# A change to a kernel

A Trainium2 kernel in raw Bass. Each change is traced through the code before it is run; then its result is given, and at the end why.

## The inputs

From the reference program:

~~~python
D_MODEL = 1024
BATCH = 1
SEQ = 256
DEPTH = 1
N_MEM = 256
GDN_HEADS = 4
GDN_DK = 128
GDN_DV = 128
GDN_CONV = 4
GDN_CHUNK = 64
DIFF_HEADS = 4
DIFF_DQK = 64
DIFF_DV = 2 * DIFF_DQK
Q_BLOCK = 128
XA_HEADS = 4
XA_DH = D_MODEL // XA_HEADS
N_EXPERTS = 32
TOP_K = 4
D_FF = D_MODEL
SWIGLU_ALPHA = 1.702
SWIGLU_LIMIT = 7.0
MOE_BLOCK = 128
LN_EPS = 1e-5
RMS_EPS = 1e-6
DEEPNORM_ALPHA = (2 * DEPTH) ** 0.25
DEEPNORM_BETA = (8 * DEPTH) ** -0.25
GDN_QK_W = GDN_HEADS * GDN_DK
GDN_V_W = GDN_HEADS * GDN_DV
DIFF_QK_W = DIFF_HEADS * 2 * DIFF_DQK
DIFF_V_W = DIFF_HEADS * DIFF_DV
MIX_WIDTH = GDN_V_W + DIFF_V_W
IN_SIZES = (GDN_QK_W, GDN_QK_W, GDN_V_W, GDN_V_W, GDN_HEADS, GDN_HEADS, DIFF_QK_W, DIFF_QK_W, DIFF_V_W)
IN_COLS = sum(IN_SIZES)
kernel_name = 'hybrid_gdn_diffattn_memxattn_moe_deepnorm'
~~~

The reference program's inputs, by name, type and shape:

~~~text
x: float32 [1, 256, 1024]
mem: float32 [1, 256, 1024]
w_in: float32 [1, 1024, 3592]
gdn_conv_w: float32 [1, 4, 1, 1536]
gdn_a_log: float32 [1, 4]
gdn_dt_bias: float32 [1, 4]
gdn_norm_w: float32 [1, 128]
diff_lq1: float32 [1, 64]
diff_lk1: float32 [1, 64]
diff_lq2: float32 [1, 64]
diff_lk2: float32 [1, 64]
diff_norm_w: float32 [1, 128]
w_out: float32 [1, 1024, 1024]
ln1_g: float32 [1, 1024]
ln1_b: float32 [1, 1024]
xa_wq: float32 [1, 1024, 1024]
xa_wk: float32 [1, 1024, 1024]
xa_wv: float32 [1, 1024, 1024]
xa_wo: float32 [1, 1024, 1024]
ln2_g: float32 [1, 1024]
ln2_b: float32 [1, 1024]
router_w: float32 [1, 1024, 32]
router_b: float32 [1, 32]
exp_w_gate: float32 [1, 32, 1024, 1024]
exp_b_gate: float32 [1, 32, 1024]
exp_w_up: float32 [1, 32, 1024, 1024]
exp_b_up: float32 [1, 32, 1024]
exp_w_down: float32 [1, 32, 1024, 1024]
exp_b_down: float32 [1, 32, 1024]
ln3_g: float32 [1, 1024]
ln3_b: float32 [1, 1024]
~~~

## The kernel

This version passes the check below. Parts that the changes do not touch are left out, as marked.

~~~python
from contextlib import ExitStack
import numpy as np
import concourse.bass as bass
from concourse import mybir
F32 = mybir.dt.float32
I32 = mybir.dt.int32
ALU = mybir.AluOpType
ACT = mybir.ActivationFunctionType
AX_X = mybir.AxisListType.X
P = 128
D_MODEL = 1024
SEQ = 256
TB = SEQ // P
KC = D_MODEL // P
HALF = D_MODEL // 2
# ... lines 16 to 18 left out
RMS_EPS = 1e-6
HEADS = 4
GDN_DK = 128
GDN_TAPS = 4
CONV_CHUNKS = 12
# ... lines 24 to 29 stand in the diff
XA_SCALE = 256 ** -0.5
NEG = -3.0e38
N_EXPERTS = 32
TOP_K = 4
CAP = 64
MAX_BLOCKS = N_EXPERTS + SEQ * TOP_K // CAP
# ... lines 36 to 45 stand in the diff
    out = np.zeros((P, K_END), np.float32)
    out[:, K_ID:K_ID + P] = r == c
    out[:, K_UT:K_UT + P] = r <= c
    out[:, K_US:K_US + P] = r < c
    out[:, K_ONE:K_ONE + P] = 1.0
    future = np.where(c > r, NEG, 0.0)
    out[:, K_CM:K_CM + P] = future
    out[:, K_CM + 2 * P:K_CM + 3 * P] = future
# ... lines 54 to 71 stand in the diff
    u += [(f"qk{i}", "A") for i in range(4)] + [(f"v{i}", "A") for i in range(2)]
    u += [("z0", "A"), ("gcum", "D"), ("R0", "D"), ("R1", "D"), ("z1", "A")]
# ... lines 74 to 89 stand in the diff
    u += [("xs3", "D"), ("vm2", "A"), ("pT0", "A"), ("pT1", "A"), ("vm3", "A"), ("pT2", "A"), ("oT0", "A"), ("oT1", "A")]
    u += [("pT3", "A"), ("oT2", "A"), ("oT3", "A")]
    u += [("wo0", "D"), ("wo1", "D"), ("wo2", "D"), ("x2T0", "A"), ("x2T1", "A"), ("wo3", "D"), ("bT", "A")]
    u += [("x2T2", "A"), ("x2T3", "D"), ("router", "D")] + [(f"acc{i}", "kept") for i in range(4)]
    u += [("pos", "D"), ("GT", "A"), ("xg0", "A"), ("cum", "D"), ("xgT0", "D"), ("etab", "D")]
    return u
UNITS = unit_table()
UNIT_AT = {name: i for i, (name, _) in enumerate(UNITS)}
N_UNITS = len(UNITS)
LAST_USE = {"cum": "router", "xgT0": "pos", "etab": "GT"}
def bank_at(name):
    return UNIT_AT[LAST_USE.get(name, name)] % 8
def before_in_bank(name):
    return LAST_USE[name] if name in LAST_USE else UNITS[UNIT_AT[name] - 8][0]
def emptied(name):
    at = UNIT_AT[name]
    engine = UNITS[at][1]
    return engine, sum(e == engine for _, e in UNITS[:at + 1])
# ... lines 108 to 115 left out
SLOTS = 6
G0, U0, G1, U1, D0, D1 = range(6)
ROLE_INPUT = ["exp_w_gate", "exp_w_up", "exp_w_gate", "exp_w_up", "exp_w_down", "exp_w_down"]
ROLE_SLOT = [(N_ATT + r) % SLOTS for r in range(SLOTS)]
SLOT_COLS = 4 * D_MODEL
ROLE_EARLIER = [sum(i % SLOTS == s for i in range(N_ATT)) for s in ROLE_SLOT]
def trunk_kernel(nc, d, out):
    ctx = ExitStack()
    with ctx:
        def sb(name, cols, dt=F32, rows=P):
            return ctx.enter_context(nc.sbuf_tensor(name, [rows, cols], dt))
        def sem(name):
            return ctx.enter_context(nc.semaphore(name))
# ... lines 129 to 155 left out
        mem3 = mem_mem[:, :].rearrange("p (b n) -> p b n", b=TB)
        memT = memT_mem[:, :].rearrange("p (k t) -> p k t", k=KC)
        cin = conv_in[:, :].rearrange("p (c t) -> p c t", c=CONV_CHUNKS)
        cout = conv_out[:, :].rearrange("p (c t) -> p c t", c=CONV_CHUNKS)
        qn, kn, vT = cout[:, 0:4, :], cout[:, 4:8, :], cout[:, 8:12, :]
        def pairs(mem, at, n=PAIRS):
            return mem[:, at:at + n * P].rearrange("p (g s) -> p g s", g=n)
        Dm, DT, L = pairs(conv_in, 0), pairs(conv_in, 1024), pairs(conv_in, 2048)
        X, XT, u_sb = Dm, DT, L
        wT, S_sb = pairs(conv_in, 0, 4), pairs(conv_in, 512, 4)
        BT = pairs(conv_out, 2048)
        LT, M1, AT, kbg, vbeta = pairs(lt_mem, 0), pairs(m1_mem, 0), pairs(at_mem, 0), pairs(kv_mem, 0), pairs(kv_mem, 1024)
        ktail, qd = pairs(tail_mem, 0, 4), pairs(tail_mem, 512, 4)
        gB, diff, vnew = M1, LT, pairs(lt_mem, 0, 4)
# ... lines 170 to 172 left out
        dqk3 = dqk[:, :].rearrange("p (k t) -> p k t", k=KC)
        dv3 = dv[:, :].rearrange("p (b n) -> p b n", b=TB)
        km3 = km[:, :].rearrange("p (k t) -> p k t", k=KC)
# ... lines 176 to 178 left out
        o_flat = m1_mem
        od_sb = conv_out[:, 2048:3072]
        xp = kv_mem[:, :].rearrange("p (h b m) -> p h b m", h=4, b=TB)
        pT = mem_mem[:, :].rearrange("p (h m t) -> p h m t", h=4, m=TB)
        oT = conv_in[:, 0:2048].rearrange("p (k t) -> p k t", k=KC)
        ident = kst[:, K_ID:K_ID + P]
        upper = kst[:, K_UT:K_UT + P]
        strict = kst[:, K_US:K_US + P]
# ... lines 187 to 194 stand in the diff
        at = [0]
        def take(n):
            at[0] += n
            return small[:, at[0] - n:at[0]]
        columns = take(80)
# ... lines 200 to 231 left out
        def tile_b(v, n, k):
            return v.unsqueeze(1).broadcast_to([P, n, k])
# ... lines 234 to 263 left out
        unit_filled = sem("unit_filled")
        act_emptied = sem("act_emptied")
        dve_emptied = sem("dve_emptied")
# ... lines 267 to 269 left out
        ld_x, ld_const, ld_lev, ld_mem, ld_vec, ld_ba = (sem(n) for n in ("ld_x", "ld_const", "ld_lev", "ld_mem", "ld_vec", "ld_ba"))
# ... lines 271 to 280 left out
        gate_step = sem("gate_step")
        qk_normed = sem("qk_normed")
        dec_in, dec_exp, dec_ready = sem("dec_in"), sem("dec_exp"), sem("dec_ready")
        qd_in, qd_exp = sem("qd_in"), sem("qd_exp")
        l2_exp = sem("l2_exp")
# ... lines 286 to 291 stand in the diff
        vnew_ready = sem("vnew_ready")
        lam_in, lam_exp = sem("lam_in"), sem("lam_exp")
        sm_in, sm_exp = sem("sm_in"), sem("sm_exp")
        a_ready = sem("a_ready")
        mix_ready = sem("mix_ready")
# ... lines 297 to 317 left out
        def wait_emptied(eng, name):
            engine, count = emptied(name)
            eng.wait_ge(act_emptied if engine == "A" else dve_emptied, count)
        block = ctx.enter_context(nc.Block())
        @block.sync
        def _(sp):
# ... lines 324 to 328 left out
            for i, (name, col, cols, half) in enumerate(ATTENTION_LOADS):
                if i >= SLOTS:
                    sp.wait_ge(ring_used, i - SLOTS + 1)
                src = d[name][0, :, col:col + cols].rearrange("(k p) n -> p k n", p=P)
                if half is None:
                    dst = ring[:, (i % SLOTS) * 4096:(i % SLOTS + 1) * 4096].rearrange("p (k n) -> p k n", k=KC)
                else:
                    dst, src = slots[i % SLOTS], src[:, 4 * half:4 * half + 4, :]
                sp.dma_start(dst, src).then_inc(ring_full[i % SLOTS], 16)
            def load_role(role, e, odd, ahead=0):
                w = d[ROLE_INPUT[role]][0, ahead:].rearrange("e (h p j) n -> e h p (j n)", h=2, j=4)
                h = (0, 0, 1, 1, 0, 1)[role]
                at = weights_at(role, odd)
                dst = main[:, at:at + SLOT_COLS]
                src = w[bass.ds(e, 1), h, :, :].rearrange("e p n -> p (e n)")
                sp.dma_start(dst, src).then_inc(odd_full[role] if odd else ring_full[ROLE_SLOT[role]], 16)
# ... lines 345 to 349 left out
            sp.wait_ge(unit_filled, UNIT_AT["xs3"] + 1)
# ... lines 351 to 353 left out
            sp.wait_ge(unit_filled, UNIT_AT["oT3"] + 1)
# ... lines 355 to 358 left out
            sp.wait_ge(unit_filled, UNIT_AT["router"] + 1)
# ... lines 360 to 365 left out
            def load_expert(e, ahead, odd):
                done = blocks_through(e, ahead - 2)
                sp.wait_ge(gu0_used, done)
                load_role(G0, e, odd, ahead)
                load_role(U0, e, odd, ahead)
                sp.wait_ge(gu_done, done * 2)
                load_role(G1, e, odd, ahead)
                load_role(U1, e, odd, ahead)
                sp.wait_ge(d0_used, done)
                load_role(D0, e, odd, ahead)
                sp.wait_ge(y_done, done)
# ... lines 377 to 389 left out
        def _(pool):
# ... lines 391 to 396 left out
                                   ALU.mult).then_inc(sq_ready, 1)
            pool.wait_ge(dec_exp, 1)
            pool.affine_select(out=Dm, in_=Dm, pattern=[[0, PAIRS], [-1, P]], compare_op=ALU.is_gt, fill=0.0,
                               base=0, channel_multiplier=1).then_inc(dec_ready, 1)
# ... lines 401 to 414 stand in the diff
                pool.tensor_tensor(BT, LT, tile_b(levT[level], PAIRS, P), ALU.mult).then_inc(bt_ready, 1)
            def root(i, v):
                pool.wait_ge(var_in, i + 1)
                pool.tensor_tensor(v, v, minus_half[:, 0:v.shape[1]], ALU.pow).then_inc(var_out, 1)
# ... lines 419 to 423 left out
            for i, name in enumerate(("x1T3", "x2T3")):
                root(4 + 2 * i, rstd)
                root(5 + 2 * i, rstd)
                pool.wait_ge(unit_filled, UNIT_AT[name] + 1)
# ... lines 428 to 431 left out
            pool.sem_inc(y_copied, 1)
            pool.sem_inc(gselT_ready, 1)
# ... lines 434 to 438 left out
        def _(act):
            act.dma_start(kst[:, :], d["consts"][:, 0:N_CONST]).then_inc(ld_const, 16)
            act.dma_start(columns_raw[0:48, :], d["gdn_conv_w"][0].rearrange("t o (c p) -> (t o c) p", p=P)).then_inc(ld_cols, 16)
            for i, name in enumerate(("ln1_g", "ln1_b", "ln2_g", "ln2_b")):
                act.dma_start(columns_raw[48 + 8 * i:56 + 8 * i, :], d[name][0].rearrange("(k p) -> k p", p=P)).then_inc(ld_cols, 16)
            for i, name in enumerate(["diff_lq1", "diff_lk1", "diff_lq2", "diff_lk2"]):
                act.dma_start(lam_raw[:, 64 * i:64 * i + 64], d[name][0:1, :].partition_broadcast(P)).then_inc(ld_vec, 16)
# ... lines 446 to 452 stand in the diff
                act.dma_start(ln_b, d[name + "_b"][0:1, :].partition_broadcast(P)).then_inc(ld_ln, 16)
            def filled(name):
                act.wait_ge(unit_filled, UNIT_AT[name] + 1)
                return bank(name)
            def empty(name, dst, src=None, func=ACT.Copy, **kw):
                ps = filled(name)
                act.activation(dst, ps[:, :] if src is None else src(ps), func, **kw).then_inc(act_emptied, 1)
            def as3(n):
                return lambda ps: ps[:, :].rearrange("p (g s) -> p g s", g=n)
# ... lines 462 to 472 left out
            empty("qk0", cin[:, 0:2, PAD:], as3(2))
            empty("qk1", cin[:, 2:4, PAD:], as3(2))
            silu(0)
            empty("qk2", cin[:, 4:6, PAD:], as3(2))
            silu(1)
            empty("qk3", cin[:, 6:8, PAD:], as3(2))
            silu(2)
            empty("v0", cin[:, 8:10, PAD:], as3(2))
            silu(3)
            empty("v1", cin[:, 10:12, PAD:], as3(2))
            silu(4)
            empty("z0", sz3[:, 0, :], func=ACT.Silu)
            silu(5)
            empty("z1", sz3[:, 1, :], func=ACT.Silu)
            for i in range(4):
                empty(f"ss{i}", sq_mem[:, 512 * i:512 * (i + 1)], func=ACT.Ln, bias=eps_rms)
# ... lines 489 to 502 left out
            act.wait_ge(dec_in, 3)
            act.activation(DT, DT, ACT.Exp).then_inc(dec_exp, 1)
            empty("dqk0", dqk3[:, 0:2, :], as3(2))
            empty("dqk1", dqk3[:, 2:4, :], as3(2))
# ... lines 507 to 512 stand in the diff
                empty(f"vm{i}", vm3[:, i // 2, (i % 2) * HALF:(i % 2 + 1) * HALF])
            def empty_T(name, i, dst, gains=None):
                ps = filled(f"{name}{i}")
                tok = slice((i // 2) * P, (i // 2 + 1) * P)
                if gains is None:
                    act.activation(dst[:, 4 * (i % 2):4 * (i % 2) + 4, tok], as3(4)(ps), ACT.Copy).then_inc(act_emptied, 1)
                    return
                for j in range(4):
                    k = 4 * (i % 2) + j
                    last = act.activation(dst[:, k, tok], ps[:, j * P:(j + 1) * P], ACT.Identity,
                                          scale=gains[0][:, k:k + 1], bias=gains[1][:, k:k + 1])
                last.then_inc(act_emptied, 1)
            def diff_exp(h, c):
                i = 2 * h + c
                act.wait_ge(sm_in, i + 1)
                for q, (a, b) in enumerate(((0, P), (P, 3 * P))):
                    act.activation(dp[h % 2][:, c, a:b], dp[h % 2][:, c, a:b], ACT.Exp, scale=DIFF_SCALE,
                                   bias=stat_nb[:, 4 * (h % 2) + 2 * c + q:4 * (h % 2) + 2 * c + q + 1],
                                   accum_out=stat_l[:, 4 * (h % 2) + 2 * c + q:4 * (h % 2) + 2 * c + q + 1]).then_inc(sm_exp, 1)
            def empty_aT(h):
                empty(f"aT{h}", aT[:, h, :], lambda ps: ps[:, 0:384])
            def empty_head_out(name, dst, i, b, col):
                ps = filled(name)
                for h in range(HEADS):
# ... lines 537 to 568 stand in the diff
            empty_head_out("OD0", od_sb[:, 0:512], 2, 0, 512)
            empty_head_out("OD1", od_sb[:, 512:1024], 3, 1, 512)
            empty_vm(1)
            act.wait_ge(mix_ready, 2)
            for w, n in enumerate(["exp_b_gate", "exp_b_up"]):
                act.dma_start(m1_mem[0:2 * N_EXPERTS, HALF * w:HALF * (w + 1)],
                              d[n][0].rearrange("e (f c) -> (e f) c", f=2)).then_inc(ld_bias, 16)
            empty_T("mixT", 0, xT)
            empty_T("mixT", 2, xT)
            for i in range(3):
                empty_T("x1T", i, xT, (gcol1, bcol1))
# ... lines 580 to 585 left out
            def empty_pT(h):
                empty(f"pT{h}", pT[:, h, :, :], as3(2))
            def empty_oT(h):
                empty(f"oT{h}", oT[:, 2 * h:2 * h + 2, :], as3(2))
            empty("xq0", dqk3[:, 0:2, :], as3(2))
            empty("xq1", dqk3[:, 2:4, :], as3(2))
            cross_exp(0)
            empty("xq2", dqk3[:, 4:6, :], as3(2))
            cross_exp(1)
            empty("xq3", dqk3[:, 6:8, :], as3(2))
# ... lines 596 to 640 left out
        def _(pe):
# ... lines 642 to 646 left out
            def need(*names):
                for name in names:
                    wait_emptied(pe, name)
            def arrived(i):
                pe.wait_ge(ring_full[i % SLOTS], 16 * (i // SLOTS + 1))
            dv_w = ring[:, 0:4096].rearrange("p (k n) -> p k n", k=KC)
            def transpose_block(name, src, chunks):
                ps = begin(name)
                for j, c in enumerate(chunks):
                    last = pe.transpose(ps[:, j * P:(j + 1) * P], src[:, c * P:(c + 1) * P], ident)
                last.then_inc(unit_filled, 1)
            def channel_major(name, w, chunks, src):
# ... lines 659 to 663 left out
                last.then_inc(unit_filled, 1)
            def token_major(name, srcT, b, w, col, parts=()):
# ... lines 666 to 671 left out
                last.then_inc(unit_filled, 1)
            def through(*loads):
                return lambda k: slots[loads[k // 4] % SLOTS][:, k % 4, :]
            def used_up(n, after):
                pe.wait_ge(unit_filled, UNIT_AT[after] + 1)
                pe.sem_inc(ring_used, n)
# ... lines 678 to 688 left out
            last.then_inc(unit_filled, 1)
# ... lines 690 to 697 left out
            pe.transpose(ps[:, 0:80], columns_raw, ident[0:80, 0:80]).then_inc(unit_filled, 1)
            arrived(1)
            for i in range(4):
# ... lines 701 to 706 left out
                last.then_inc(unit_filled, 1)
# ... lines 708 to 715 left out
            pe.matmul(ps[:, 0:PAIRS], upper, g_log, start=True, stop=True).then_inc(unit_filled, 1)
            for g in range(TB):
# ... lines 718 to 720 left out
                last.then_inc(unit_filled, 1)
            token_major("z1", xT, 1, through(2, 3), 512)
            for i in range(4):
                pe.wait_ge(sq_ready, i + 1)
                ps = begin(f"ss{i}")
                pe.matmul(ps[:, :], ones, sq_mem[:, 512 * i:512 * (i + 1)], start=True, stop=True).then_inc(unit_filled, 1)
            arrived(4)
            arrived(5)
            def dqk_unit(i):
                channel_major(f"dqk{i}", through(4, 5), (2 * i, 2 * i + 1), xT)
            def dv_unit(b):
                token_major(f"dv{b}", xT, b, lambda k: dv_w[:, k, :], 0)
            def km_unit(i):
                channel_major(f"km{i}", through(7, 8), (2 * i, 2 * i + 1), memT)
            def vm_unit(i):
                token_major(f"vm{i}", memT, i // 2, through(11, 12), (i % 2) * HALF)
            def per_head(name, product):
                ps = begin(name)
                for h in range(HEADS):
                    last = product(ps[:, h * P:(h + 1) * P], h)
                last.then_inc(unit_filled, 1)
            dqk_unit(0)
            used_up(2, "z1")
            pe.wait_ge(silu_ready, 6)
            for b in range(TB):
                per_head(f"vtok{b}", lambda o, h: pe.transpose(o, vT[:, h, b * P:(b + 1) * P], ident))
            pe.wait_ge(qk_normed, 4)
            for name, other in (("KK", kn), ("KQ", qn)):
                for b in range(TB):
                    tok = slice(b * P, (b + 1) * P)
                    per_head(f"{name}{b}", lambda o, h: pe.matmul(o, kn[:, h, tok], other[:, h, tok], start=True, stop=True))
            for b in range(TB):
                per_head(f"ktok{b}", lambda o, h: pe.transpose(o, kn[:, h, b * P:(b + 1) * P], ident))
            dqk_unit(1)
            for g in range(TB):
                pe.wait_ge(lmat_ready, g + 1)
                per_head(f"LT{g}", lambda o, h: pe.transpose(o, L[:, 4 * g + h, :], ident))
            dqk_unit(2)
            def scores(h):
                ps2 = [begin(f"sc{h}_0"), begin(f"sc{h}_1")]
                for q, (a, b) in enumerate(((0, P), (P, 3 * P))):
                    for c in range(2):
                        rows = slice(DIFF_D * c, DIFF_D * (c + 1))
                        last = pe.matmul(ps2[c][:, a:b], dqk3[rows, h, q * P:(q + 1) * P], dqk3[rows, 4 + h, 0:b - a],
                                         start=True, stop=True)
                        if q == 1:
                            last.then_inc(unit_filled, 1)
            def attention_T(h):
                pe.wait_ge(a_ready, h + 1)
                ps = begin(f"aT{h}")
# ... lines 771 to 785 stand in the diff
                        per_head(f"X{level}_{g}", lambda o, h: pe.matmul(o, XT[:, 4 * g + h, :], M1[:, 4 * g + h, :],
# ... lines 787 to 831 stand in the diff
            arrived(12)
            vm_unit(0)
            need("aT3", "dv1")
            per_head("OD0", lambda o, h: pe.matmul(o, aT[:, h, 0:P], dv3[:, 0, h * P:(h + 1) * P], start=True, stop=True))
            ps = begin("OD1")
            for h in range(HEADS):
                for j in range(2):
                    last = pe.matmul(ps[:, h * P:(h + 1) * P], aT[:, h, (1 + j) * P:(2 + j) * P], dv3[:, j, h * P:(h + 1) * P],
                                     start=(j == 0), stop=(j == 1))
            last.then_inc(unit_filled, 1)
            vm_unit(1)
            def tokens_T(name, i, src):
                transpose_block(f"{name}{i}", src[:, i // 2, :], range(4 * (i % 2), 4 * (i % 2) + 4))
            pe.wait_ge(mix_ready, 4)
            for i in range(4):
                tokens_T("mixT", i, mem3)
            arrived(9)
            arrived(10)
# ... lines 850 to 864 left out
            def cross_scores(h):
# ... lines 866 to 871 left out
                last.then_inc(unit_filled, 1)
# ... lines 873 to 885 left out
            xq_part(0, 1).then_inc(unit_filled, 1)
            xq_part(1, 1).then_inc(unit_filled, 1)
            cross_scores(0)
            xq_part(2, 1).then_inc(unit_filled, 1)
# ... lines 890 to 894 left out
            def probs_T(h):
# ... lines 896 to 900 left out
                last.then_inc(unit_filled, 1)
            def cross_out(h):
# ... lines 903 to 911 left out
                last.then_inc(unit_filled, 1)
# ... lines 913 to 935 left out
            last.then_inc(unit_filled, 1)
# ... lines 937 to 957 left out
            route_block(1, ((0, "x2T2"), (4, "x2T3"))).then_inc(unit_filled, 1)
            pe.wait_ge(y_zero, 2)
            for i in range(4):
                ps = warm_bank if i == 0 else begin(f"acc{i}")
                pe.matmul(ps[:, :], gselT[:, 0:P], kst[:, 0:512], start=True, stop=False).then_inc(unit_filled, 1)
# ... lines 963 to 968 left out
            pe.matmul(ps[0:32, 64:65], M[:, 32:64], ones[:, 0:1], start=False, stop=True).then_inc(unit_filled, 1)
# ... lines 970 to 973 left out
            last.then_inc(unit_filled, 1)
# ... lines 975 to 986 left out
            gather(begin("xg0")).then_inc(unit_filled, 1)
# ... lines 988 to 990 left out
            pe.matmul(ps[0:1, 32:64], nblk[0:32, 0:1], upper[0:32, 0:32], start=True, stop=True).then_inc(unit_filled, 1)
            need("xg0")
            gathered_T(begin("xgT0")).then_inc(unit_filled, 1)
            pe.wait_ge(cnt_ready, 2)
            ps = begin("etab")
            pe.matmul(ps[0:1, 0:64], ones[0:32, 0:1], emask, start=True, stop=True).then_inc(unit_filled, 1)
# ... lines 997 to 1005 left out
            pe.sem_inc(gselT_done, 1)
            pe.wait_ge(tab_ready, 1)
            blocks = pe.value_load(itab[0:1, T_CUM + N_EXPERTS - 1:T_CUM + N_EXPERTS], min_val=N_EXPERTS, max_val=MAX_BLOCKS)
            with pe.Fori(0, blocks) as n:
                e = pe.value_load(itab[0:1, bass.ds(n + T_E, 1)], min_val=0, max_val=N_EXPERTS - 1)
                parity = pe.to_reg(e % 2)
                def work(odd):
                    def arrived(role):
                        if odd:
                            pe.wait_ge(odd_full[role], e * 8 + 8)
                        else:
                            pe.wait_ge(ring_full[ROLE_SLOT[role]], e * 8 + 16 * (ROLE_EARLIER[role] + 1))
                    def weights(role, k, half):
                        at = weights_at(role, odd) + (k % 4) * D_MODEL + half * HALF
# ... lines 1020 to 1082 left out
        def _(dve):
            tt, ts, stt = dve.tensor_tensor, dve.tensor_scalar, dve.scalar_tensor_tensor
            def filled(name):
                dve.wait_ge(unit_filled, UNIT_AT[name] + 1)
                return bank(name)
            def as3(ps, n):
                return ps[:, :].rearrange("p (g s) -> p g s", g=n)
            for i in range(4):
                dve.tensor_copy(xT[:, 4 * (i % 2):4 * (i % 2) + 4, (i // 2) * P:(i // 2 + 1) * P], as3(filled(f"xT{i}"), 4)).then_inc(dve_emptied, 1)
            ps = filled("ba")
            dve.tensor_copy(ba, ps[:, 0:16]).then_inc(dve_emptied, 1)
            dve.tensor_copy(columns, filled("columns")[:, 0:80]).then_inc(dve_emptied, 1)
# ... lines 1095 to 1115 left out
            dve.sem_inc(gate_step, 1)
# ... lines 1117 to 1137 left out
            dve.sem_inc(lam_in, 1)
            ts(dnw_keep[:, :], dnw, 1.0 - LAMBDA_INIT, None, ALU.mult)
            dve.tensor_copy(gcum, filled("gcum")[:, 0:PAIRS]).then_inc(dve_emptied, 1)
            dve.drain()
            dve.sem_inc(gate_step, 1)
            for g in range(TB):
# ... lines 1144 to 1148 left out
                tt(diff[:, 4 * g:4 * g + 4, :], ps, row_b(gcum[:, 4 * g:4 * g + 4], 4, P), ALU.subtract).then_inc(dve_emptied, 1)
            dve.drain()
            dve.sem_inc(dec_in, 1)
# ... lines 1152 to 1154 left out
            tt(sz[:, :].rearrange("p (g s) -> p g s", g=PAIRS), sz[:, :].rearrange("p (g s) -> p g s", g=PAIRS),
               tile_b(gnw, PAIRS, P), ALU.mult)
            for i in range(4):
                dve.wait_ge(l2_exp, i + 1)
                part = conv_out[:, 512 * i:512 * (i + 1)]
# ... lines 1160 to 1163 left out
            tt(qd, qd, qn[:, :, P:SEQ], ALU.mult)
            dve.wait_ge(exp_ready, 6)
            tt(begs, beta, eg, ALU.mult)
            for g in range(TB):
                tt(vbeta[:, 4 * g:4 * g + 4, :], as3(filled(f"vtok{g}"), 4), row_b(beta[:, 4 * g:4 * g + 4], 4, P),
                   ALU.mult).then_inc(dve_emptied, 1)
            dve.wait_ge(dec_ready, 1)
            for g in range(TB):
                ps = as3(filled(f"KK{g}"), 4)
                for h in range(HEADS):
                    i = 4 * g + h
                    last = stt(L[:, i, :], ps[:, h, :], beta[:, i:i + 1], Dm[:, i, :], ALU.mult, ALU.mult)
                dve.drain()
                dve.sem_inc(dve_emptied, 1)
                dve.sem_inc(lmat_ready, 1)
            dve.wait_ge(dec_ready, 2)
            for g in range(TB):
                tt(AT[:, 4 * g:4 * g + 4, :], as3(filled(f"KQ{g}"), 4), DT[:, 4 * g:4 * g + 4, :], ALU.mult).then_inc(dve_emptied, 1)
            ps = as3(filled("ktok0"), 4)
            tt(ktail, ps, row_b(tails[:, 0:4], 4, P), ALU.mult)
# ... lines 1184 to 1193 stand in the diff
            dve.drain()
            ts(neglam, neglam, LAMBDA_INIT, None, ALU.subtract)
            def shifted(h, c):
                if h >= 2:
                    dve.wait_ge(unit_filled, UNIT_AT[f"aT{h - 2}"] + 1)
                s = 4 * (h % 2) + 2 * c
                ps = filled(f"sc{h}_{c}")
                p = dp[h % 2][:, c, :]
                tt(p, ps[:, 0:384], causal, ALU.add).then_inc(dve_emptied, 1)
                dve.drain()
                dve.reduce_max(stat_mx[:, s:s + 1], p[:, 0:P], AX_X)
                dve.reduce_max(stat_mx[:, s + 1:s + 2], p[:, P:384], AX_X)
                dve.drain()
                ts(stat_nb[:, s:s + 2], stat_mx[:, s:s + 2], -DIFF_SCALE, None, ALU.mult).then_inc(sm_in, 1)
            def combine(h):
                dve.wait_ge(sm_exp, 4 * h + 4)
                s = 4 * (h % 2)
                dve.reciprocal(stat_r[:, s:s + 4], stat_l[:, s:s + 4])
                dve.drain()
                ts(stat_r[:, s + 2:s + 4], stat_r[:, s + 2:s + 4], neglam, None, ALU.mult)
                for q, (a, b) in enumerate(((0, P), (P, 384))):
                    ts(dp[h % 2][:, 0, a:b], dp[h % 2][:, 0, a:b], stat_r[:, s + q:s + q + 1], None, ALU.mult)
                dve.drain()
                for q, (a, b) in enumerate(((0, P), (P, 384))):
# ... lines 1218 to 1224 stand in the diff
                        ps = as3(filled(f"X{level}_{g}"), 4)
                        tt(X[:, gs, :], X[:, gs, :], ps, ALU.subtract).then_inc(dve_emptied, 1)
# ... lines 1227 to 1237 stand in the diff
                ts(part, part, 1.0 / P, RMS_EPS, ALU.mult, ALU.add).then_inc(var_in, 1)
                roots[0] += 1
            def normed(src, i, b, col, weights):
                dve.wait_ge(var_out, i + 1)
                for h in range(HEADS):
                    last = stt(mem3[:, b, col + h * P:col + (h + 1) * P], src[:, h * P:(h + 1) * P],
                               rs16[:, 4 * i + h:4 * i + h + 1], weights(h), ALU.mult, ALU.mult)
# ... lines 1245 to 1258 stand in the diff
            wait_emptied(dve, "O1")
            mean_square(1)
            wait_emptied(dve, "OD0")
            mean_square(2)
            wait_emptied(dve, "OD1")
            mean_square(3)
            normed(o_flat[:, 0:512], 0, 0, 0, gate(0))
            normed(o_flat[:, 512:1024], 1, 1, 0, gate(1))
# ... lines 1267 to 1269 left out
            def standardise(b):
# ... lines 1271 to 1277 left out
                return ts(xb, xb, mv[:, 0:1], rstd, ALU.subtract, ALU.mult)
            def residual(name, b, h):
                part = x3[:, b, h * HALF:(h + 1) * HALF]
                stt(part, part, ALPHA, filled(name)[:, :], ALU.mult, ALU.add).then_inc(dve_emptied, 1)
                dve.drain()
                dve.bn_stats(bn3[:, h, :], part)
            def gains(b, loads, g=ln_g, bias=ln_b):
                dve.wait_ge(ld_ln, loads)
                dve.drain()
                tt(x3[:, b, :], x3[:, b, :], g, ALU.mult)
                dve.drain()
                return tt(x3[:, b, :], x3[:, b, :], bias, ALU.add)
            def norm_both(unit, transposed, loads):
                for b in range(TB):
# ... lines 1292 to 1294 left out
                    if b == 0:
                        dve.wait_ge(unit_filled, UNIT_AT[transposed + "1"] + 1)
                        gains(0, loads).then_inc(ln_ready, 1)
            def empty_T(name, gains):
                ps = filled(name)
                for j in range(4):
                    k = 4 + j
                    last = ts(xT[:, k, P:2 * P], ps[:, j * P:(j + 1) * P], gains[0][:, k:k + 1], gains[1][:, k:k + 1],
                              ALU.mult, ALU.add)
                last.then_inc(dve_emptied, 1)
            for b in range(TB):
                dve.tensor_copy(xT[:, 4:8, b * P:(b + 1) * P], as3(filled(f"mixT{2 * b + 1}"), 4)).then_inc(dve_emptied, 1)
            norm_both("h", "x1T", 32)
            empty_T("x1T3", (gcol1, bcol1))
            def cross_probs(h):
                dve.wait_ge(xsm_exp, 2 * h + 2)
                dve.sem_inc(dve_emptied, 1)
                dve.reciprocal(stat_r[:, 2 * h:2 * h + 2], stat_l[:, 2 * h:2 * h + 2])
                dve.drain()
                tt(xp[:, h, :, :], xp[:, h, :, :], row_b(stat_r[:, 2 * h:2 * h + 2], 2, 256), ALU.mult).then_inc(xp_ready, 1)
# ... lines 1315 to 1327 left out
            tt(l3, ps[:, 0:64].rearrange("p (b n) -> p b n", b=2), rb.unsqueeze(1).broadcast_to([P, 2, 32]), ALU.add)\
                .then_inc(dve_emptied, 1)
# ... lines 1330 to 1336 left out
            dve.sem_inc(rt_in, 1)
# ... lines 1338 to 1353 left out
            tt(gpad[:, :, :, 0:N_EXPERTS], G3.unsqueeze(2).broadcast_to([P, TB, 2, N_EXPERTS]),
               gsum.unsqueeze(2).unsqueeze(3).broadcast_to([P, TB, 2, N_EXPERTS]), ALU.mult).then_inc(route_ready, 1)
# ... lines 1356 to 1362 left out
            dve.sem_inc(dve_emptied, 1)
# ... lines 1364 to 1377 left out
            dve.sem_inc(cnt_ready, 1)
# ... lines 1379 to 1382 left out
            dve.sem_inc(dve_emptied, 1)
            ts(emask, iota[0:32, :], cumc[0:32, 1:2], None, ALU.is_ge).then_inc(cnt_ready, 1)
            dve.tensor_copy(xgT, filled("xgT0")[:, :].rearrange("p (k s) -> p k s", k=4)).then_inc(dve_emptied, 1)
            ps = filled("etab")
            ts(erow, ps[0:1, 0:64], float(N_EXPERTS - 1), None, ALU.min).then_inc(dve_emptied, 1)
# ... lines 1388 to 1390 left out
            dve.sem_inc(tab_ready, 1)
            dve.sem_inc(xgT_ready, 1)
# ... lines 1393 to 1395 left out
            with dve.Fori(0, blocks) as n:
# ... lines 1397 to 1420 left out
                for f in range(2):
                    dve.wait_ge(sig_ready, n * 2 + (f + 1))
                    tt(sig[:, f, :, :], mu[:, f, :, :], sig[:, f, :, :], ALU.mult).then_inc(hT_ready, 1)
# ... lines 1424 to 1447 left out
            tt(x3[:, 0, :], x3[:, 0, :], ln3_g, ALU.mult).then_inc(fin_in, 1)
# ... lines 1449 to 1455 left out
def kernel(**inputs):
# ... lines 1457 to 1462 left out
    for name in _INS:
        a = _np.ascontiguousarray(inputs[name])
        arrays[f"in_{name}_dram"] = a
        args[name] = nc.dram_tensor(f"in_{name}_dram", a.shape, _mybir.dt.from_np(a.dtype), kind="ExternalInput").ap()
    a = constants()
    arrays["in_consts_dram"] = a
    args["consts"] = nc.dram_tensor("in_consts_dram", a.shape, _mybir.dt.from_np(a.dtype), kind="ExternalInput").ap()
# ... lines 1470 to 1473 left out
~~~

## The check

Each version is built for the chip and then run in the instruction-level simulator with its race detector on. The run must end, and the outputs must be finite and agree with the reference within bounds. A version can fail by a data race, a semaphore race, a deadlock, NaN or inf, wrong values, a read of memory that it has not written, or a refusal by the build. The simulator fills memory that was never written with NaN and refuses most reads of bytes that still belong to an earlier tile. The race detector takes semaphore waits and drains, with what follows from them, as order. Queue order serves between TensorE's matmuls and transposes, except in the row-tile case below; on another engine it does not order a compute instruction's write after an earlier compute instruction's read, whatever the distance. It also counts as data races, when nothing orders them, two engines on one PSUM bank and 32-partition quadrant, reads included; two matmuls from different row tiles of one tiling mode into one bank and quadrant; and two Pool instructions in which different Q7 cores both read or both write the same 16 partitions, the cores being counted from each operand's start partition. A wait on an engine's compute instruction covers its earlier compute instructions. Most reads of SBUF or PSUM bytes last written under another tensor's name are refused, padding included.

## Change 1, to the kernel above

~~~diff
--- before.py
+++ after.py
@@ -24,6 +24,7 @@
 PAD = GDN_TAPS - 1
 PAIRS = TB * HEADS
 LEVELS = 7
+FIRST_LEVEL = 5
 DIFF_D = 64
 DIFF_SCALE = DIFF_D ** -0.5
 LAMBDA_INIT = 0.8 - 0.6
@@ -36,10 +37,11 @@
 SWIGLU_ALPHA = 1.702
 SWIGLU_LIMIT = 7.0
 C_QK, C_VZ, C_BA, C_DQK, C_DV, IN_COLS = 0, 1024, 2048, 2056, 3080, 3592
-K_ID, K_IOTA, K_UT, K_US, K_ONE, K_CM, K_LEV0, K_LEVT = 0, 128, 192, 320, 448, 576, 960, 1088
-N_CONST = K_LEV0
-N_LEVEL_MASKS = P * (LEVELS + 1)
-K_END = K_LEV0 + N_LEVEL_MASKS
+K_ID, K_IOTA, K_UT, K_US, K_ONE, K_CM, K_SOLVE = 0, 128, 192, 320, 448, 576, 960
+N_CONST = K_SOLVE
+S_EYE, S_BLOCK, S_LEVT = 0, 256, 260
+N_SOLVE = S_LEVT + P * (LEVELS - FIRST_LEVEL)
+K_END = K_SOLVE + N_SOLVE
 def constants():
     r = np.arange(P)[:, None]
     c = np.arange(P)[None, :]
@@ -54,18 +56,16 @@
     out[:, K_IOTA:K_IOTA + CAP] = np.arange(CAP)
     def below(t, s, size):
         return (t // (2 * size) == s // (2 * size)) & (t % (2 * size) >= size) & (s % (2 * size) < size)
-    out[:, K_LEV0:K_LEV0 + P] = below(r, c, 1)
-    for level in range(LEVELS):
-        at = K_LEVT + P * level
+    eye = out[:, K_SOLVE + S_EYE:K_SOLVE + S_EYE + 256].reshape(P, 32, 8)
+    eye[:] = np.arange(32)[None, :, None] == 8 * (r % 4)[:, :, None] + np.arange(8)[None, None, :]
+    out[:, K_SOLVE + S_BLOCK:K_SOLVE + S_BLOCK + 4] = r // 32 == np.arange(4)[None, :]
+    for level in range(FIRST_LEVEL, LEVELS):
+        at = K_SOLVE + S_LEVT + P * (level - FIRST_LEVEL)
         out[:, at:at + P] = below(c, r, 1 << level)
     return out
 LEVEL_FILL = {
-    1: [("dqk3", "A")],
-    2: [("dv0", "A")],
-    3: [("dv1", "A")] + [(f"memT{i}", "A") for i in range(4)],
-    4: [("sc0_0", "D"), ("sc0_1", "D"), ("km0", "A")],
-    5: [("sc1_0", "D"), ("sc1_1", "D"), ("km1", "A"), ("aT0", "A")],
-    6: [("sc2_0", "D"), ("sc2_1", "D"), ("km2", "A"), ("aT1", "A")],
+    5: [("sc0_0", "D"), ("sc0_1", "D"), ("dv1", "A")],
+    6: [("sc1_0", "D"), ("sc1_1", "D"), ("km0", "A"), ("aT0", "A")],
 }
 def unit_table():
     u = [(f"xT{i}", "D") for i in range(4)] + [("ba", "D"), ("columns", "D")]
@@ -74,16 +74,17 @@
     u += [(f"ss{i}", "A") for i in range(4)]
     u += [("dqk0", "A"), ("vtok0", "D"), ("vtok1", "D")]
     u += [("KK0", "D"), ("KK1", "D"), ("KQ0", "D"), ("KQ1", "D"), ("ktok0", "D"), ("ktok1", "D"), ("dqk1", "A")]
-    u += [("LT0", "A"), ("LT1", "A"), ("dqk2", "A")]
-    for level in range(1, LEVELS):
+    u += [("LT0", "A"), ("LT1", "A"), ("dqk2", "A"), ("dqk3", "A"), ("dv0", "A")] + [(f"memT{i}", "A") for i in range(4)]
+    for level in range(FIRST_LEVEL, LEVELS):
         u += [(f"M{level}_0", "A"), (f"M{level}_1", "A")]
         for g in range(TB):
             if level < LEVELS - 1:
                 u += [(f"X{level}_{g}", "D")]
             u += [(f"XT{level}_{g}", "D")]
         u += LEVEL_FILL[level]
-    u += [("U0", "A"), ("U1", "A"), ("WT", "A"), ("sc3_0", "D"), ("sc3_1", "D"), ("S", "A"), ("O0", "A"), ("aT2", "A")]
-    u += [("WS", "D"), ("km3", "A"), ("O1", "A"), ("aT3", "A"), ("vm0", "A"), ("OD0", "A"), ("OD1", "A"), ("vm1", "A")]
+    u += [("U0", "A"), ("U1", "A"), ("WT", "A"), ("sc2_0", "D"), ("sc2_1", "D"), ("S", "A"), ("O0", "A"), ("aT1", "A")]
+    u += [("km1", "A"), ("WS", "D"), ("sc3_0", "D"), ("sc3_1", "D"), ("km2", "A"), ("aT2", "A"), ("O1", "A")]
+    u += [("km3", "A"), ("aT3", "A"), ("vm0", "A"), ("OD0", "A"), ("OD1", "A"), ("vm1", "A")]
     u += [("mixT0", "A"), ("mixT1", "D"), ("mixT2", "A"), ("mixT3", "D")]
     u += [("h0", "D"), ("h1", "D"), ("h2", "D"), ("x1T0", "A"), ("x1T1", "A"), ("h3", "D"), ("x1T2", "A"), ("x1T3", "D")]
     u += [("xq0", "A"), ("xq1", "A"), ("xs0", "D"), ("xq2", "A"), ("xs1", "D"), ("xq3", "A"), ("xs2", "D")]
@@ -187,8 +188,12 @@
         ones = kst[:, K_ONE:K_ONE + P]
         causal = kst[:, K_CM:K_CM + 3 * P]
         iota = kst[:, K_IOTA:K_IOTA + CAP]
-        lev0 = ln_mem[:, 0:P]
-        levT = [ln_mem[:, P * (1 + i):P * (2 + i)] for i in range(LEVELS)]
+        levT = {level: ln_mem[:, S_LEVT + P * i:S_LEVT + P * (i + 1)] for i, level in enumerate(range(FIRST_LEVEL, LEVELS))}
+        block_mask = ln_mem[:, S_BLOCK:S_BLOCK + 4]
+        solved = ln_mem[:, S_EYE:S_EYE + 256].rearrange("p (r j) -> p r j", j=8)
+        factor = conv_out[:, 0:1024].rearrange("p (k r) -> p k r", k=32)
+        products = conv_out[:, 1024:1280]
+        diag, diag_X, diag_XT = (conv_out[:, 256 * i:256 * (i + 1)].rearrange("p (g c) -> p g c", g=PAIRS) for i in (5, 6, 7))
         ln_g, ln_b = ln_mem[:, 0:D_MODEL], ln_mem[:, D_MODEL:2 * D_MODEL]
         ln3_at = ROLE_SLOT[G0] * SLOT_COLS
         ln3_g, ln3_b = ring[:, ln3_at:ln3_at + D_MODEL], ring[:, ln3_at + D_MODEL:ln3_at + 2 * D_MODEL]
@@ -286,6 +291,7 @@
         eps_set = sem("eps_set")
         var_in, var_out = sem("var_in"), sem("var_out")
         lmat_ready = sem("lmat_ready")
+        diag_ready = sem("diag_ready")
         x_init = sem("x_init")
         xt_init = sem("xt_init")
         bt_ready = sem("bt_ready")
@@ -401,14 +407,19 @@
             pool.wait_ge(dec_exp, 2)
             pool.affine_select(out=DT, in_=DT, pattern=[[0, PAIRS], [1, P]], compare_op=ALU.is_ge, fill=0.0,
                                base=0, channel_multiplier=-1).then_inc(dec_ready, 1)
+            pool.wait_ge(lmat_ready, 2)
+            pool.wait_ge(unit_filled, UNIT_AT["ktok1"] + 1)
+            for q in range(4):
+                rows = slice(32 * q, 32 * q + 32)
+                pool.drain()
+                last = pool.tensor_tensor(diag[rows, :, :], ident[rows, rows].unsqueeze(1).broadcast_to([32, PAIRS, 32]),
+                                          L[rows, :, rows], ALU.subtract)
+            last.then_inc(diag_ready, 1)
+            pool.drain()
             wait_emptied(pool, "LT1")
-            wait_emptied(pool, "KQ1")
             pool.wait_ge(ld_lev, 16)
-            pool.tensor_tensor(XT, LT, tile_b(levT[0], PAIRS, P), ALU.mult)
-            pool.drain()
-            pool.tensor_tensor(XT, tile_b(ident, PAIRS, P), XT, ALU.subtract).then_inc(xt_init, 1)
-            for level in range(1, LEVELS):
-                if level == 1:
+            for level in range(FIRST_LEVEL, LEVELS):
+                if level == FIRST_LEVEL:
                     wait_emptied(pool, "vtok1")
                 else:
                     pool.wait_ge(unit_filled, UNIT_AT[f"M{level - 1}_1"] + 1)
@@ -446,7 +457,7 @@
             for dst, name in ((gnw, "gdn_norm_w"), (dnw, "diff_norm_w")):
                 act.dma_start(dst, d[name][0:1, :].partition_broadcast(P)).then_inc(ld_vec, 16)
             act.dma_start(mem3, d["mem"][0].rearrange("(b p) n -> p b n", p=P)).then_inc(ld_mem, 16)
-            act.dma_start(ln_mem[:, 0:N_LEVEL_MASKS], d["consts"][:, K_LEV0:K_LEV0 + N_LEVEL_MASKS]).then_inc(ld_lev, 16)
+            act.dma_start(ln_mem[:, 0:N_SOLVE], d["consts"][:, K_SOLVE:K_END]).then_inc(ld_lev, 16)
             act.dma_start(rb, d["router_b"][0:1, :].partition_broadcast(P)).then_inc(ld_rt, 16)
             def load_gains(name):
                 act.dma_start(ln_g, d[name + "_g"][0:1, :].partition_broadcast(P)).then_inc(ld_ln, 16)
@@ -507,6 +518,8 @@
             for g in range(TB):
                 empty(f"LT{g}", LT[:, 4 * g:4 * g + 4, :], as3(4))
             empty("dqk2", dqk3[:, 4:6, :], as3(2))
+            empty("dqk3", dqk3[:, 6:8, :], as3(2))
+            empty("dv0", dv3[:, 0, :])
             def empty_km(i):
                 empty(f"km{i}", km3[:, 2 * i:2 * i + 2, :], as3(2))
             def empty_vm(i):
@@ -537,32 +550,35 @@
                     act.activation(mem3[:, b, col + h * P:col + (h + 1) * P], ps[:, h * P:(h + 1) * P], ACT.Square,
                                    accum_out=rs16[:, 4 * i + h:4 * i + h + 1])
                 act.activation(dst, ps[:, :], ACT.Copy).then_inc(act_emptied, 1)
-            for level in range(1, LEVELS):
+            for i in range(4):
+                empty_T("memT", i, memT)
+            for level in range(FIRST_LEVEL, LEVELS):
                 for g in range(TB):
                     empty(f"M{level}_{g}", M1[:, 4 * g:4 * g + 4, :], as3(4))
-                if level == 1:
-                    empty("dqk3", dqk3[:, 6:8, :], as3(2))
-                elif level <= 3:
-                    empty(f"dv{level - 2}", dv3[:, level - 2, :])
-                if level == 3:
-                    for i in range(4):
-                        empty_T("memT", i, memT)
-                if level >= 4:
-                    diff_exp(level - 4, 0)
-                    diff_exp(level - 4, 1)
-                    empty_km(level - 4)
-                    if level > 4:
-                        empty_aT(level - 5)
+                if level == FIRST_LEVEL:
+                    empty("dv1", dv3[:, 1, :])
+                    diff_exp(0, 0)
+                    diff_exp(0, 1)
+                else:
+                    empty_km(0)
+                    empty_aT(0)
+                    diff_exp(1, 0)
+                    diff_exp(1, 1)
             for g in range(TB):
                 empty(f"U{g}", u_sb[:, 4 * g:4 * g + 4, :], as3(4))
             empty("WT", wT, as3(4))
             empty("S", S_sb, as3(4))
             empty_head_out("O0", o_flat[:, 0:512], 0, 0, 0)
+            empty_aT(1)
+            diff_exp(2, 0)
+            diff_exp(2, 1)
+            empty_km(1)
+            empty_km(2)
             empty_aT(2)
+            empty_head_out("O1", o_flat[:, 512:1024], 1, 1, 0)
             diff_exp(3, 0)
             diff_exp(3, 1)
             empty_km(3)
-            empty_head_out("O1", o_flat[:, 512:1024], 1, 1, 0)
             empty_aT(3)
             load_gains("ln1")
             empty_vm(0)
@@ -771,15 +787,22 @@
                 for j in range(3):
                     last = pe.transpose(ps[:, j * P:(j + 1) * P], dp[h % 2][:, 0, j * P:(j + 1) * P], ident)
                 last.then_inc(unit_filled, 1)
+            dqk_unit(3)
+            arrived(6)
+            dv_unit(0)
+            used_up(2, "dqk3")
+            pe.wait_ge(ld_mem, 16)
+            for i in range(4):
+                transpose_block(f"memT{i}", mem3[:, i // 2, :], range(4 * (i % 2), 4 * (i % 2) + 4))
             pe.wait_ge(x_init, 1)
-            pe.wait_ge(xt_init, 1)
-            for level in range(1, LEVELS):
-                pe.wait_ge(bt_ready, level)
+            for level in range(FIRST_LEVEL, LEVELS):
+                pe.wait_ge(bt_ready, level - FIRST_LEVEL + 1)
                 for g in range(TB):
-                    if level > 1:
+                    if level > FIRST_LEVEL:
                         need(f"X{level - 1}_{g}", f"XT{level - 1}_{g}")
                     per_head(f"M{level}_{g}", lambda o, h: pe.matmul(o, BT[:, 4 * g + h, :], X[:, 4 * g + h, :],
                                                                    start=True, stop=True))
+                pe.wait_ge(xt_init, 1)
                 for g in range(TB):
                     need(f"M{level}_{g}")
                     if level < LEVELS - 1:
@@ -787,45 +810,40 @@
                                                                        start=True, stop=True))
                     per_head(f"XT{level}_{g}", lambda o, h: pe.matmul(o, M1[:, 4 * g + h, :], XT[:, 4 * g + h, :],
                                                                     start=True, stop=True))
-                if level == 1:
-                    dqk_unit(3)
-                elif level == 2:
-                    arrived(6)
-                    dv_unit(0)
-                    used_up(2, "dqk3")
-                elif level == 3:
+                if level == FIRST_LEVEL:
+                    need("dqk3")
+                    scores(0)
                     dv_unit(1)
-                    pe.wait_ge(ld_mem, 16)
-                    for i in range(4):
-                        transpose_block(f"memT{i}", mem3[:, i // 2, :], range(4 * (i % 2), 4 * (i % 2) + 4))
                 else:
-                    if level == 4:
-                        need("memT3", "dqk3")
-                        used_up(1, "dv1")
-                        arrived(7)
-                        arrived(8)
-                    scores(level - 4)
-                    km_unit(level - 4)
-                    if level > 4:
-                        attention_T(level - 5)
+                    scores(1)
+                    need("memT3")
+                    arrived(7)
+                    arrived(8)
+                    km_unit(0)
+                    attention_T(0)
+                    used_up(1, "dv1")
             for g in range(TB):
                 need(f"XT{LEVELS - 1}_{g}")
                 per_head(f"U{g}", lambda o, h: pe.matmul(o, XT[:, 4 * g + h, :], vbeta[:, 4 * g + h, :], start=True, stop=True))
             per_head("WT", lambda o, h: pe.matmul(o, kbg[:, 4 + h, :], XT[:, 4 + h, :], start=True, stop=True))
-            scores(3)
+            scores(2)
             need("U0")
             per_head("S", lambda o, h: pe.matmul(o, ktail[:, h, :], u_sb[:, h, :], start=True, stop=True))
             per_head("O0", lambda o, h: pe.matmul(o, AT[:, h, :], u_sb[:, h, :], start=True, stop=True))
-            attention_T(2)
+            attention_T(1)
+            km_unit(1)
             need("WT", "S")
             per_head("WS", lambda o, h: pe.matmul(o, wT[:, h, :], S_sb[:, h, :], start=True, stop=True))
-            km_unit(3)
+            scores(3)
+            km_unit(2)
+            attention_T(2)
             pe.wait_ge(vnew_ready, 1)
             ps = begin("O1")
             for h in range(HEADS):
                 pe.matmul(ps[:, h * P:(h + 1) * P], qd[:, h, :], S_sb[:, h, :], start=True, stop=False)
                 last = pe.matmul(ps[:, h * P:(h + 1) * P], AT[:, 4 + h, :], vnew[:, h, :], start=False, stop=True)
             last.then_inc(unit_filled, 1)
+            km_unit(3)
             attention_T(3)
             used_up(2, "km3")
             arrived(11)
@@ -1184,10 +1202,25 @@
             tt(kbg[:, 0:4, :], ps, row_b(begs[:, 0:4], 4, P), ALU.mult).then_inc(dve_emptied, 1)
             tt(kbg[:, 4:8, :], as3(filled("ktok1"), 4), row_b(begs[:, 4:8], 4, P), ALU.mult).then_inc(dve_emptied, 1)
             dve.wait_ge(ld_lev, 16)
-            tt(X, L, tile_b(lev0, PAIRS, P), ALU.mult)
-            dve.drain()
-            tt(X, tile_b(ident, PAIRS, P), X, ALU.subtract).then_inc(x_init, 1)
-            dve.wait_ge(xt_init, 1)
+            dve.wait_ge(diag_ready, 1)
+            dve.transpose(factor, diag.rearrange("p g k -> p k g").unsqueeze(3).broadcast_to([P, 32, PAIRS, 4]))
+            dve.drain()
+            for r in range(1, 32):
+                done = solved[:, 0:r + 1, :].rearrange("p k j -> p j k")
+                product = products[:, 0:8 * (r + 1)].rearrange("p (j k) -> p j k", j=8)
+                tt(product, factor[:, 0:r + 1, r].unsqueeze(1).broadcast_to([P, 8, r + 1]), done, ALU.mult)
+                dve.drain()
+                dve.reduce_sum(solved[:, r, :], product, AX_X)
+                dve.drain()
+            def spread(dst, src):
+                return tt(dst.rearrange("p g (b c) -> p g b c", b=4), src.unsqueeze(2).broadcast_to([P, PAIRS, 4, 32]),
+                          block_mask.unsqueeze(1).unsqueeze(3).broadcast_to([P, PAIRS, 4, 32]), ALU.mult)
+            dve.transpose(diag_X.rearrange("p g (d j) -> p j g d", j=8), solved.rearrange("p r j -> p j r"))
+            dve.drain()
+            spread(X, diag_X).then_inc(x_init, 1)
+            dve.transpose(diag_XT, diag_X)
+            dve.drain()
+            spread(XT, diag_XT).then_inc(xt_init, 1)
             dve.drain()
             dve.wait_ge(lam_exp, 1)
             tt(neglam, lamv[:, 1:2], lamv[:, 0:1], ALU.subtract)
@@ -1218,7 +1251,7 @@
                     last = stt(dp[h % 2][:, 0, a:b], dp[h % 2][:, 1, a:b], stat_r[:, s + 2 + q:s + 3 + q], dp[h % 2][:, 0, a:b],
                                ALU.mult, ALU.add)
                 last.then_inc(a_ready, 1)
-            for level in range(1, LEVELS):
+            for level in range(FIRST_LEVEL, LEVELS):
                 for g in range(TB):
                     gs = slice(4 * g, 4 * g + 4)
                     if level < LEVELS - 1:
@@ -1227,11 +1260,10 @@
                     ps = as3(filled(f"XT{level}_{g}"), 4)
                     tt(XT[:, gs, :], XT[:, gs, :], ps, ALU.subtract).then_inc(dve_emptied, 1)
                 dve.drain()
-                if level >= 4:
-                    if level > 4:
-                        combine(level - 5)
-                    shifted(level - 4, 0)
-                    shifted(level - 4, 1)
+                if level > FIRST_LEVEL:
+                    combine(0)
+                shifted(level - FIRST_LEVEL, 0)
+                shifted(level - FIRST_LEVEL, 1)
             roots = [0]
             def mean_square(i):
                 part = rs16[:, 4 * i:4 * i + 4]
@@ -1245,14 +1277,17 @@
                 last.then_inc(mix_ready, 1)
             def gate(b):
                 return lambda h: sz3[:, b, h * P:(h + 1) * P]
+            combine(1)
+            shifted(2, 0)
+            shifted(2, 1)
+            ps = as3(filled("WS"), 4)
+            wait_emptied(dve, "U1")
+            tt(vnew, u_sb[:, 4:8, :], ps, ALU.subtract).then_inc(vnew_ready, 1)
+            dve.drain()
+            dve.sem_inc(dve_emptied, 1)
             combine(2)
             shifted(3, 0)
             shifted(3, 1)
-            ps = as3(filled("WS"), 4)
-            wait_emptied(dve, "U1")
-            tt(vnew, u_sb[:, 4:8, :], ps, ALU.subtract).then_inc(vnew_ready, 1)
-            dve.drain()
-            dve.sem_inc(dve_emptied, 1)
             combine(3)
             wait_emptied(dve, "O0")
             mean_square(0)
~~~

### Trace

1. Hunks in order.
- Constants: `FIRST_LEVEL = 5`; `N_SOLVE` = 260 + 128·2 = 516 columns (eye 0:256, block mask 256:260, two level masks).
- `LEVEL_FILL` and `unit_table`: levels 1-4 go; dqk3, dv0 and memT0-3 move forward; the tail is reordered, so banks shift.
- New views: `solved`, `block_mask`, `levT` in `ln_mem`; `factor` conv_out 0:1024, `products` 1024:1280, `diag` 1280:1536, `diag_X` 1536:1792, `diag_XT` 1792:2048.
- New semaphore `diag_ready`.
- Pool: four 32-partition subtracts into `diag`; the XT start and `wait_emptied(pool, "KQ1")` go.
- ACT: shorter constant load; emptying order changed.
- PE: units reordered; `xt_init` wait moved into the loop; `used_up(1, "dv1")` moved.
- DVE: transposes and a 31-trip substitution; it now increments `x_init` and `xt_init`; softmax steps reordered.

2. Unit order. With a = index of LT0: LT1 a+1, dqk2 +2, dqk3 +3, dv0 +4, memT0-3 +5..8, M5_0 +9, M5_1 +10, X5_0 +11, XT5_0 +12, X5_1 +13, XT5_1 +14, sc0_0 +15, sc0_1 +16, dv1 +17, M6_0 +18, M6_1 +19, XT6_0 +20, XT6_1 +21, sc1_0 +22, sc1_1 +23, km0 +24, aT0 +25, U0 +26, U1 +27, WT +28, sc2 +29/30, S +31, O0 +32, aT1 +33, km1 +34, WS +35, sc3 +36/37, km2 +38, aT2 +39, O1 +40, km3 +41, aT3 +42. PE issues in this order. ACT empties dqk2, dqk3, dv0, memT, M5, dv1, M6, km0, aT0, U0, U1, WT, S, O0, aT1, km1, km2, aT2, O1, km3, aT3, which is the "A" subsequence. DVE empties X5_0, XT5_0, X5_1, XT5_1, sc0, XT6, sc1, sc2, WS, sc3, the "D" subsequence. The counts from `emptied` hold.

3. Is there a wait cycle? The body of `begin` is left out; `before_in_bank` points eight units back.
- `scores(0)` needs LT+7 and LT+8 (memT2, memT3) emptied, which ACT does early.
- `attention_T(0)` needs `a_ready` 1 from `combine(0)`, which needs `sm_exp` 4. ACT gives that after dv1, before M6.
- `attention_T(1)`: ACT runs `diff_exp(1, ·)` after `empty_aT(0)`, and DVE's `shifted(1, ·)` needs only sc1. Then `combine(1)` follows.
- `attention_T(2)` (+39): `diff_exp(2, ·)` follows `empty_aT(1)`; `combine(2)` follows the WS emptying (+35). sc3_0 (+36) needs WT emptied, sc3_1 needs sc2_0.
- `shifted(3)` needs aT1 filled. aT3 needs `diff_exp(3)`, which follows O1 (+40).
- `used_up(1, "dv1")` now follows `arrived(7)`, `arrived(8)`. Load 8 needs `ring_used` ≥ 3, and the two printed `used_up(2, ...)` alone give 4.
No cycle forms.

4. Pool writes to `diag` (1280:1536). `cout` chunks are 256 wide, so these bytes are `kn` chunk 5. PE reads them through KK, KQ and ktok1; `pool.wait_ge(unit_filled, UNIT_AT["ktok1"] + 1)` orders the write. `L` is covered by `lmat_ready` 2. The four instructions start at partitions 0, 32, 64, 96, write disjoint rows, and each is preceded by `pool.drain()`. The earlier full-width `affine_select` and the later BT product are also separated by drains. The increment on the last covers the earlier three. Operands are SBUF only, with both inputs starting on the same partition.

5. DVE overwrites of conv_out. `factor` overwrites `qn`, last read by PE in KQ1 and by DVE in `tt(qd, qd, qn...)`. The drains in the KK loop and `filled("ktok1")` close both. `products`, `diag_X` and `diag_XT` sit in `kn`, closed by the same wait. All of them are slices of `conv_out`. The earlier readers of `conv_out` by `part` precede those drains.

6. `spread(X, ...)` overwrites Dm, read by the `stt` into L, and a drain follows that read. `spread(XT, ...)` overwrites DT, read by the AT product on DVE itself; the drains in the substitution loop replace the removed KQ1 wait. The removed `dve.wait_ge(xt_init, 1)` is replaced by the `dve.drain()` after the second spread. `diag_X` is read by a spread and by a transpose, both reads. BT (2048:3072) still waits on `vtok1` emptied, and at level 6 on M5_1 filled. `bt_ready` counts 1, 2 match `level - FIRST_LEVEL + 1`.

7. Values of the substitution. `diag[32q+a, g, k]` = δ(a,k) − L_g[32q+a, 32q+k]. The transpose input is free-ordered (k, g, d), so each k is a 32-wide block with column c = 4g+d. The Trainium skill, "VectorE: DVE Perf Modes", states that this transpose acts on independent 32×32 blocks. So `factor[32q+4g+d, k, a]` = diag entry (a, k) of pair g. `solved[p, r, j]` starts as δ(r, 8(p%4)+j), and p%4 = d. Trip r = 1 sums k = 0, 1: −L[1,0]·X[0] + 1·e₁. Trip r = 31 uses 8·32 = 256 product columns, exactly 1024:1280. This is forward substitution for (I+L)⁻¹. Drains order product, reduction and the next trip. The second transpose has input blocks j, columns r, and output `diag_X[32q+r, g, 8d+j]`, the inverse entry (r, 8d+j). `diag_XT` transposes each g block. `block_mask` places block q at columns 32q. Level 5 uses size 32 and level 6 size 64, which completes the 128 inverse.

8. Operand legality. Both new transposes pair a 4-dimensional pattern with a 3-dimensional one of equal count (1024, then 256), one with a zero step. The Trainium skill does not say whether the builder accepts unequal shapes here. Three free dimensions fit the 4-D operand layout. This stays an open risk, not a finding.

9. Moved reads on PE.
- `km_unit(0)` has `need("memT3")`.
- `dv_unit(0)` reads slot 0 after `arrived(6)`.
- dv1 (+17) writes `dv3` as before.
- `scores(0)` follows `need("dqk3")`. Its two banks separate the row tiles c = 0 and c = 1.
- M1 emptying at level 5 overwrites gB, long finished. At level 6 the M6 fill follows XT5 in PE order.
- `vnew` overwrites LT, which Pool reads for BT level 6. WS filled follows M6, which waited for `bt_ready` 2.
- `load_gains("ln1")` overwrites `ln_mem`. ACT has waited on fills after M5, which waited for `x_init`, and the last `block_mask` read is behind `xt_init`, which X5 waited for. `levT[6]` is behind `bt_ready` 2.

10. The `dp` buffers. `shifted(2)` writes `dp[0]` after aT0 is filled. Its c = 1 half was read by `combine(0)`, and drains in `shifted(1)` intervene. `shifted(3)` writes `dp[1]` after aT1 is filled, and `combine(1)` is behind several drains. `combine(1)` writes `stat_r[4:8]` and `combine(2)` rewrites `stat_r[0:4]`, with drains between. ACT's `diff_exp(2)` rewrites `stat_l[0:4]` after `sm_in` 5, raised by DVE after `combine(0)` read it. `shifted(2)` writes `stat_nb[0:4]` after the `sm_exp` 4 and 8 waits. The `stat_mx` rewrite follows the drain inside `shifted`.

11. Weighing. No certain fault shows in the printed lines: counts agree, no cycle forms, and the algebra gives the inverse. The riskiest new access is Pool's write of `diag` over `kn`, closed by the ktok1 wait and the `pool.drain()` before each quadrant. The residual risks are a builder refusal of the transposes with unequal shapes and the Q7-core rule on quadrant-start operands. The forecast is a pass.

Verdict before the run: it passes the check (chance of passing: 62 in 100).

### Result

The version passed the check. It also gave the right result on a Trainium2 chip.

## Why change 1 passed

A near version failed with a data race:

~~~text
RaceCondition: Serialization hazard (Pool instruction with Q7 core 2 reading SBUF partitions 32-47 then Pool instruction with Q7 core 0 reading SBUF partitions 32-47): the earlier instruction is Pool instruction #14 and engine Pool is only synchronized with Pool instructions through #13 when the current instruction issues; two Q7 cores both reading, or both writing, the same 16 SBUF partitions at the same time can corrupt data and hang the Pool engine (seen on trn2 hardware). Make the Pool engine wait for the earlier instruction's completion before it issues the current one.
Earlier instruction:
[cut]
~~~

From that version to this one:

~~~diff
--- before.py
+++ after.py
@@ -412,7 +412,9 @@
             for q in range(4):
                 rows = slice(32 * q, 32 * q + 32)
+                pool.drain()
                 last = pool.tensor_tensor(diag[rows, :, :], ident[rows, rows].unsqueeze(1).broadcast_to([32, PAIRS, 32]),
                                           L[rows, :, rows], ALU.subtract)
             last.then_inc(diag_ready, 1)
+            pool.drain()
             wait_emptied(pool, "LT1")
             pool.wait_ge(ld_lev, 16)
~~~

The most fragile new place is Pool's loop that writes `diag` in four 32-partition pieces. The deciding rule comes from the check's text and the message: Q7 cores are counted from each operand's start partition, and two Pool instructions in which different cores both read, or both write, the same 16 partitions need an order between them.

In a full-width instruction such as the `affine_select` on `DT`, core 2 serves partitions 32-47. In trip q = 1, `rows` is 32:64, so core 0 serves partitions 32-47. That is the pairing in the near version's message, core 2 then core 0, both reading. The pair is likely the `DT` select (#14) and trip q = 1; the message names neither. The waits on `lmat_ready` and `unit_filled` before the loop do not cover that select: DVE raises `lmat_ready` after `dec_ready` 1 only, which fits "synchronized … through #13".

The `pool.drain()` inside the loop closes this. The `pool.drain()` after the loop separates the pieces from the full-width BT product, where the core map changes back; no run lacking only that drain is shown. The hazard concerns partitions, not bytes, and is real on trn2.

The trace in hindsight. The forecast was right. Step 4 decided it: the drains separate the quadrant instructions from the `affine_select` and the BT product. It did not work out the core 2 / core 0 pairing.

Step 3 is right in "`scores(0)` needs LT+7 and LT+8 (memT2, memT3) emptied, which ACT does early": sc0_0 is +15, so these two are right for the banks; the step stands but rests on the left-out `begin` and ring counts. Step 9 is loosely worded in "dv1 (+17) writes `dv3` as before": the unit fills a PSUM bank; ACT's `empty("dv1", ...)` writes `dv3`.

Step 8 miscounts in "Both new transposes": the change adds three, and the third, `dve.transpose(diag_XT, diag_X)`, pairs two patterns of equal shape. The result settles step 8's doubt on the transposes, step 11's on the Q7 rule, and step 7's algebra.

To carry over. When a change adds Pool instructions whose operands start at partition 32, 64 or 96 beside full-width ones, count the Q7 cores from each start partition and look for a drain or completion wait both before and after the offset group, even where the bytes are disjoint.
